# A change to a kernel

A Trainium2 kernel in raw Bass. Each change is traced through the code before it is run; then its result is given, and at the end why.

## The inputs

From the reference program:

~~~python
D_MODEL = 1024
BATCH = 1
SEQ = 128
DEPTH = 2
DEC_BATCH = 1
DEC_SEQ = 256
PAST_LEN = 128
GRID_W = 64
EPS = 1e-6
N_MOD = 6
POOL_GROUPS = 4
POOL_WINDOWS = (2, 4, 8, 16)
POOL_DIM = D_MODEL // 2
POOL_GROUP_DIM = POOL_DIM // POOL_GROUPS
ATT_HEADS = 4
ATT_QK_DIM = 64
ATT_V_DIM = 2 * ATT_QK_DIM
ATT_QK_TOTAL = ATT_HEADS * 2 * ATT_QK_DIM
ATT_DIM = ATT_HEADS * ATT_V_DIM
ROPE_BASE = 10000.0
Q_BLOCK = 128
SSD_DIM = D_MODEL // 2
SSD_HEAD_DIM = 64
SSD_HEADS = SSD_DIM // SSD_HEAD_DIM
SSD_GROUPS = 2
SSD_STATE = 128
SSD_CONV_W = 3
SSD_CHUNK = 128
SSD_XBC_DIM = SSD_DIM + 2 * SSD_GROUPS * SSD_STATE
MIX_DIM = POOL_DIM + ATT_DIM + SSD_DIM
IN_SIZES = (POOL_DIM, ATT_QK_TOTAL, ATT_QK_TOTAL, ATT_DIM, SSD_DIM, SSD_XBC_DIM, 2 * SSD_HEADS)
IN_DIM = sum(IN_SIZES)
FFN_DIM = ((8 * D_MODEL // 3 + 127) // 128) * 128
FFN_CONV_W = 3
kernel_name = 'hybrid_flow_prefix_trunk'
~~~

The reference program's inputs, by name, type and shape:

~~~text
x_prompt: float32 [1, 128, 1024]
x_sample: float32 [1, 256, 1024]
c: float32 [1, 1024]
cache_attn_k: float32 [1, 2, 128, 4, 2, 64]
cache_attn_v: float32 [1, 2, 128, 4, 128]
state_ssd: float32 [1, 2, 2, 8, 64, 128]
c_ctx: float32 [1024]
w_mod: float32 [2, 1024, 6144]
b_mod: float32 [2, 6144]
norm1_g: float32 [2, 1024]
w_in: float32 [2, 1024, 3600]
pool_w: float32 [2, 4, 128, 128]
pool_scale: float32 [2, 512]
att_lambda: float32 [2, 4, 64]
att_subln_g: float32 [2, 128]
ssd_conv_w: float32 [2, 3, 1024]
ssd_conv_b: float32 [2, 1024]
ssd_dt_bias: float32 [2, 2, 8]
ssd_A_log: float32 [2, 2, 8]
ssd_D: float32 [2, 8]
ssd_norm_g: float32 [2, 512]
w_gate: float32 [2, 1024, 3072]
b_gate: float32 [2, 3072]
w_branch: float32 [2, 1536, 1024]
w_out: float32 [2, 1024, 1024]
norm2_g: float32 [2, 1024]
ffn_w_up: float32 [2, 1024, 5632]
ffn_conv_w: float32 [2, 3, 5632]
ffn_conv_b: float32 [2, 5632]
ffn_w_down: float32 [2, 2816, 1024]
final_norm_g: float32 [1024]
~~~

## The kernel

This version passes the check below. Parts that the changes do not touch are left out, as marked.

~~~python
from contextlib import ExitStack
import numpy as np
import concourse.bass as bass
from concourse import mybir
F32 = mybir.dt.float32
F32R = mybir.dt.float32r
ALU = mybir.AluOpType
ACT = mybir.ActivationFunctionType
AX = mybir.AxisListType
P = 128
D = 1024
KT = D // P
DEPTH = 2
# ... lines 14 to 17 left out
T = CTX0 + SEQ
# ... lines 19 to 21 left out
NCH = 3
# ... lines 23 to 25 left out
SSD_H, SSD_P, SSD_G = 8, 64, 2
# ... lines 27 to 31 left out
FT = FFN // P
NEG = -1e30
TINY = 1e-37
XBC, UU, QQ, KK, VV, ZZ, GATE, BRANCH, OUT, UP, DOWN = (
# ... lines 36 to 52 left out
U_OF = {u: i for i, u in enumerate(UNITS)}
# ... lines 54 to 58 left out
MODT = 6 * KT
MOD_HEAD = 2 * KT
MOD_G2 = 5 * KT
PE_SCALE = (2, 4, 6)
# ... lines 63 to 65 left out
DOWN0 = U_OF[(DOWN, 0, 0)]
PREP = DOWN0 + MOD_HEAD + 2
MIX0 = U_OF[(ZZ, 0, 0)]
UU0, BRANCH0, OUT0 = U_OF[(UU, 0, 0)], U_OF[(BRANCH, 0, 0)], U_OF[(OUT, 0, 0)]
# ... lines 70 to 105 left out
def mod_places():
# ... lines 107 to 109 left out
    for l in range(DEPTH):
        units += [(l, u) for u in FRONT if u not in ROTATED] + [(l, u) for u in (*LATE, *OUT_MODS)]
        units += [(l, UP0 + 5 * i + 7) for i in range(MODT - MOD_G2)]
        if l + 1 < DEPTH:
            units += [(l, DOWN0 + i) for i in range(MOD_HEAD + 2) if i not in (8, 17)]
# ... lines 115 to 120 left out
MOD_NO = {lu: i for i, lu in enumerate(MODS)}
# ... lines 122 to 134 left out
for _u, (_k, _j, _c) in enumerate(UNITS):
    COLS[_u] = P * (DOWN_CUTS[_c][1] - DOWN_CUTS[_c][0]) if _k == DOWN else P * KT
PAR = {}
# ... lines 138 to 145 left out
TAB = {}
# ... lines 147 to 152 left out
TAB_FIRST = TAB["le"][0]
NATT = HEADS * NCH
NY = NCH * SSD_G
# ... lines 156 to 162 stand in the diff
POOLING = (UU0 + 4, UU0 + 6, UU0 + 9, UU0 + 12)
Y_SLOTS = 2
SLOT_RMS = SLOT_Y + Y_SLOTS * NY + 1
# ... lines 166 to 168 left out
SLOT_SPLIT = U_OF[(GATE, 23, 0)] - MIX0
SLOT_RUNS = 5
ROW_SLOTS = (SLOT_Y - 2,) + tuple(SLOT_Y + Y_SLOTS * y + 1 for y in range(NY - 1))
def scan_task(s, lag=0):
    y_, rest = divmod(s - lag - SLOT_Y, Y_SLOTS)
    return y_ if rest == 0 and 0 <= y_ < NY else None
def norm_number(l, nth):
    return 2 * l + nth - 1
def count(l, per, i):
    return l * per + i + 1
class Steps:
    def __init__(self, eng, sem):
        self.eng, self.sem, self.n = eng, sem, 0
# ... lines 182 to 185 left out
def tables():
    t = np.zeros((P, NTAB), np.float32)
    def put(name, a):
        at, n = TAB[name]
        t[:, at:at + n] = a
# ... lines 191 to 210 left out
    for g, w in enumerate(WINDOWS):
# ... lines 212 to 220 left out
def build(nc, wstream, whead, par, bias, tab, xs, xp, cvec, cvec_rows, kc, vc, st0, fng, y, newk, newv, news):
    ctx = ExitStack()
    with ctx:
        def sb(name, shape, dt=F32, where=ctx):
            return where.enter_context(nc.sbuf_tensor(name, shape, dt))
        def sem(name):
            return ctx.enter_context(nc.semaphore(name))
# ... lines 228 to 234 left out
        with ExitStack() as a:
# ... lines 236 to 240 left out
        with ExitStack() as a:
# ... lines 242 to 244 left out
        with ExitStack() as a:
            ah = sb("ah", [P, FT, T], F32R, where=a)
            al = sb("al", [P, FT, T], F32R, where=a)
        with ExitStack() as a:
            junk_front = sb("junk_front", [P, 2, D], where=a)
        with ExitStack() as a:
            sb("under_late", [P, LATE_TILE * T], where=a)
# ... lines 252 to 257 stand in the diff
            qt = sb("qt", [P, HEADS, T], where=a)
            kt_ = sb("kt", [P, HEADS, PAST + T], where=a)
            vv = sb("vv", [P, 4, 4 * P], where=a)
            pr = sb("pr", [P, 2, 2, PAST + LAT], where=a)
            at_ = sb("at", [P, 2, PAST + LAT], where=a)
        with ExitStack() as a:
            xt = sb("xt", [P, NCH, 4 * P], where=a)
            bg = sb("bg", [P, NCH, 4 * P], where=a)
            hst = sb("hst", [P, 4, 4 * P], where=a)
            xw = sb("xw", [P, 4 * P], where=a)
            with ExitStack() as b:
# ... lines 269 to 272 left out
        with ExitStack() as a:
            junk_ffn = sb("junk_ffn", [P, 2, D], where=a)
            with ExitStack() as b:
                wt = sb("wt", [P, NWT, KT, P], where=b)
            sq0 = sb("sq0", [P, KT, T], where=a)
            cpad = sb("cpad", [P, KT, 32], where=a)
# ... lines 279 to 284 stand in the diff
            crow = sb("crow", [P, 2, D], where=a)
        sb("mixer_region", [P, 2 * KT * T + 2 * D])
        with ExitStack() as a:
            ada = sb("ada", [P, NCH, 2, 32], where=a)
            runs = sb("runs", [P, P], where=a)
        cv = sb("cv", [P, 2, T])
        th = sb("th", [P, 2, T])
        with ExitStack() as a:
# ... lines 293 to 319 left out
        with ExitStack() as a:
# ... lines 321 to 324 left out
        wdc = sb("wdc", [P, 48])
# ... lines 326 to 331 left out
        misc = ctx.enter_context(nc.psum_tensor("misc", [P, 512], F32))
        mix5 = ctx.enter_context(nc.psum_tensor("mix5", [P, 512], F32))
# ... lines 334 to 340 stand in the diff
        SUM_BANKS = (misc, mix5)
        row_banks = (rowf, rowb)
        ring = [cv[:, 0, :], cv[:, 1, :], th[:, 0, :], th[:, 1, :]]
        def prm_(name, i=0, n=1):
            at = PAR[name][0] + i
            return prm[:, at:at + n]
        wdt = prm_("wdt", 0, KT * 16).rearrange("p (k c) -> p k c", k=KT)
        def tab_(name):
            at, n = TAB[name]
            return tb[:, at:at + n]
# ... lines 351 to 376 left out
        unit_used = sem("unit_used")
# ... lines 378 to 401 left out
        h_lo = sem("h_lo")
# ... lines 403 to 415 left out
        qk_in = sem("qk_in")
# ... lines 417 to 419 left out
        z_done = sem("z_done")
# ... lines 421 to 443 left out
        xt_done = sem("xt_done")
        xt_in = sem("xt_in")
# ... lines 446 to 451 stand in the diff
        m_done = sem("m_done")
        y_done = sem("y_done")
# ... lines 454 to 463 left out
        st_out = sem("st_out")
# ... lines 465 to 471 left out
        SP_N1, SP_OP, SP_OT, SP_Z, SP_MG, SP_N2, SP_FF = 0, 8, 12, 16, 20, 28, 36
        NSPLIT = SP_FF + FT
# ... lines 474 to 484 left out
        def group_read(eng, l, g):
            kind, j = GROUPS[g]
            s_, per, i = {XBC: (cv_done, NCONV, j), UP: (cv_done, NCONV, 8 + j), UU: (u_in, 4, j), QQ: (qk_in, 8, j),
                          KK: (qk_in, 8, HEADS + j), VV: (v_in, NCH, j), ZZ: (z_done, 4, j), GATE: (g_done, 24, j),
# ... lines 489 to 544 left out
        def _(pool):
            step = Steps(pool, pool_step)
            nc.gpsimd.memset(cpad[:, :, :], 0.0).then_inc(zeroed, 1)
            def sum_square(j, n):
# ... lines 549 to 551 left out
                if j == 0:
                    nc.gpsimd.tensor_copy(sqa[:, :], th[:, 0, :]).then_inc(sq_sum, 1)
                else:
                    pool.wait_ge(sq_sum, POOLED_SQ * n + j)
                    nc.gpsimd.tensor_tensor(sqa[:, :], sqa[:, :], th[:, j % 2, :], ALU.add).then_inc(sq_sum, 1)
# ... lines 557 to 604 left out
            def load_rows(l, y_):
                c, g = divmod(y_, 2)
                if y_:
                    pool.wait_ge(d_done, count(l, NY, y_ - 1))
                    if y_ <= 4:
                        pool.wait_ge(eb_done, count(l, 4, y_ - 1))
                else:
                    pool.wait_ge(runs_out, 16 * (l + 1))
                for d, bank in enumerate(row_banks):
                    r0 = 32 * c + SSD_H * d + 4 * g
                    row = runs_dram[l, r0:r0 + 4, :].rearrange("h t -> (h t)")
                    pool.dma_start(bank[:, :], row.partition_broadcast(P)).then_inc(rows_in[d], 16)
            pool.wait_ge(head_done, KT // 2)
            pool.dma_start(fg[:, :], fng).then_inc(fg_in, 16)
# ... lines 619 to 631 stand in the diff
                        lo(l, u + AHEAD)
                    if u == 4:
                        clear_pads(l)
                    if u in POOLING:
                        pooling(l, POOLING.index(u))
                    if u == MIX0 + 8:
# ... lines 638 to 641 left out
                    if u == MIX0 + SLOT_RUNS:
                        put_runs(l)
                    if u - MIX0 in ROW_SLOTS:
                        load_rows(l, ROW_SLOTS.index(u - MIX0))
                    if u == MIX0 + NATT + 2:
                        pool.wait_ge(av_done, count(l, NATT, NATT - 1))
                        pool.wait_ge(k_out, 16 * (l + 1))
# ... lines 649 to 658 stand in the diff
                            nc.gpsimd.tensor_tensor(rst[:, 2 * g, :], rst[:, 2 * g, :], rst[:, 2 * g + 1, :], ALU.add) \
                                .then_inc(zsq_sum, 1)
                    if BRANCH0 + 5 <= u < BRANCH0 + 9:
                        for j in (2 * (u - BRANCH0 - 5), 2 * (u - BRANCH0 - 5) + 1):
# ... lines 663 to 669 left out
                    if OUT0 <= u < UP0:
                        if u == OUT0:
                            pool.wait_ge(misc_done, count(l, NMISC, 0))
                        sum_square(u - OUT0, norm_number(l, 1))
                    if u == DOWN0 + 2 and l + 1 < DEPTH:
                        pool.wait_ge(h_full, count(l, NFULL, NFULL - 1))
                        load_params(l + 1)
                    if u >= DOWN0 and UNITS[u][2] == 2:
                        if u == DOWN0 + 2:
# ... lines 679 to 683 left out
            pool.wait_ge(st_out, 32 * DEPTH)
# ... lines 685 to 687 left out
        def _(pe):
            mm = nc.tensor.matmul
            def mean_squares(l, i):
# ... lines 691 to 696 left out
                for (a0, a1), bank in zip(SEGS, SUM_BANKS):
                    mm(bank[:, a0:a1], ones, th[:, (KT - 2) % 2, a0:a1], start=False, stop=False)
                pe.wait_ge(sq_last, 2 * n + 1)
                mm(mz[:, A0:A1], ones, th[:, (KT - 1) % 2, A0:A1], start=False, stop=True).then_inc(sum_half, 1)
                pe.wait_ge(sq_last, 2 * n + 2)
                mm(mix5[:, B0:B1], ones, th[:, (KT - 1) % 2, B0:B1], start=False, stop=True).then_inc(misc_done, 1)
            def fill_gap():
                for _ in range(GAP_PRODUCTS):
                    mm(mix6[:, 0:T], ident, tb[:, 0:T], start=True, stop=True)
            def conditioning_rows():
                for v in range(2):
                    for k in range(KT):
                        last = mm(acc[2 * v + k // 4][:, P * (k % 4):P * (k % 4) + P],
                                  cpad[:, k, v:v + 1].to_broadcast([P, P]), ident, start=True, stop=True)
# ... lines 711 to 734 left out
            def scale_products(j):
                p = j // 2
                n, at = PE_SCALE.index(j), P * head_slots(p).index(KT + j)
# ... lines 738 to 750 left out
            def first_joint():
# ... lines 752 to 759 left out
                def tile(k, between=None):
# ... lines 761 to 763 left out
                    pe.wait_ge(h_hi, count(0, NSPLIT, SP_N1 + k))
# ... lines 765 to 768 left out
                    pe.wait_ge(h_lo, count(0, NSPLIT, SP_N1 + k))
# ... lines 770 to 789 left out
                pe.wait_ge(h_hi, count(0, NSPLIT, SP_N1 + k - 1))
                high_products(k - 1, 0)
                pe.wait_ge(h_lo, count(0, NSPLIT, SP_N1 + k - 1))
                low_product(k - 1, 0)
                pe.wait_ge(h_hi, count(0, NSPLIT, SP_N1 + k))
                high_products(k, 0)
                pe.wait_ge(h_lo, count(0, NSPLIT, SP_N1 + k))
# ... lines 797 to 816 left out
            def unit(l, u):
# ... lines 818 to 836 left out
                elif kind == BRANCH:
                    b = j // KT
                    src = ((hh, hl, 0), (hh, hl, 4), (osh, osl, 0))[b]
                    for jj in range(2):
                        g = G_OF[(BRANCH, j + jj)]
                        bank = open_bank(g)
                        for k in range(4):
                            if jj == 0 and j % KT == 0:
                                pe.wait_ge(h_lo, count(l, NSPLIT, (SP_OP, SP_OT, SP_Z)[b] + k))
# ... lines 846 to 850 left out
                elif kind == DOWN:
# ... lines 852 to 854 left out
                    for k in range(k0, k1):
                        if j == 0:
                            pe.wait_ge(h_lo, count(l, NSPLIT, SP_FF + k))
                        w1, w2 = blk(k - k0)
                        last = three(bank[:, 0:T], w1, w2, ah[:, k, :], al[:, k, :], k == 0, k == FT - 1)
                else:
# ... lines 861 to 865 left out
                    for k in range(KT - len(late)):
                        if first is not None:
                            pe.wait_ge(h_lo, count(l, NSPLIT, first + k))
                        w1, w2 = blk(k)
                        last = three(bank[:, 0:T], w1, w2, srch[:, k, :], srcl[:, k, :], k == 0, k == KT - 1)
                    for k in late:
                        pe.wait_ge(h_hi, count(l, NSPLIT, first + k))
# ... lines 873 to 875 left out
                    for k in late:
                        pe.wait_ge(h_lo, count(l, NSPLIT, first + k))
                        last = mm(bank[:, 0:T], blk(k)[0], srcl[:, k, :], start=False, stop=(k == KT - 1))
                last.then_inc(unit_used, 1)
            def joint(l, u0, split0):
# ... lines 881 to 894 left out
                for k in range(KT - 2):
                    pe.wait_ge(h_hi, count(l, NSPLIT, split0 + k))
# ... lines 897 to 900 left out
                    pe.wait_ge(h_lo, count(l, NSPLIT, split0 + k))
# ... lines 902 to 905 left out
                pe.wait_ge(h_lo, count(l, NSPLIT, split0 + KT - 2))
                product(0, KT - 2)
                pe.wait_ge(h_hi, count(l, NSPLIT, split0 + KT - 1))
# ... lines 909 to 911 left out
                pe.wait_ge(h_lo, count(l, NSPLIT, split0 + KT - 1))
# ... lines 913 to 945 left out
            def scores(l, i):
# ... lines 947 to 954 left out
                for m_, bank in enumerate((mix5, mix6)):
# ... lines 956 to 959 left out
            def transposes(l, i):
# ... lines 961 to 966 left out
                for b in range(n):
                    last = nc.tensor.transpose(mix7[:, P * b:P * b + P], pr[:, i % 2, 0, P * b:P * b + P], ident)
                last.then_inc(tr_done, 1)
            def values(l, i):
# ... lines 971 to 978 left out
                for b, v in enumerate(tiles):
# ... lines 980 to 982 left out
            def chunk(l, c):
# ... lines 984 to 991 left out
                for g in range(2):
                    nc.tensor.transpose(mix6[:, P * g:P * g + P], xbc[:, 4 + g, tok], ident)
                for g in range(2):
                    last = mm(mix6[:, P * (2 + g):P * (3 + g)], xbc[:, 4 + g, tok], xbc[:, 6 + g, tok],
                              start=True, stop=True)
# ... lines 997 to 1018 stand in the diff
                    hs = slice(SSD_P * h, SSD_P * h + SSD_P)
                    ms = slice(P * i, P * i + P)
                    if n == 0:
                        return xt[:, c, hs], ee[:, 0, ms]
# ... lines 1023 to 1025 left out
                for i0 in (0, 2):
                    for n in range(nt):
                        for i in (i0, i0 + 1):
                            out = mix7[64 * (i % 2):64 * (i % 2) + 64, P * (i // 2):P * (i // 2) + P]
# ... lines 1030 to 1032 left out
            def mixers(l, s):
# ... lines 1034 to 1053 left out
                    chunk(l, s - SLOT_X)
                if SLOT_A <= s < SLOT_A + HEADS:
                    h = s - SLOT_A
# ... lines 1057 to 1063 stand in the diff
                if s == SLOT_RMS + 1:
                    misc_turn(l, M_SSD)
                    pe.wait_ge(xt_in, count(l, NCH, NCH - 1))
                    for g, bank in enumerate(SUM_BANKS):
# ... lines 1068 to 1077 left out
            for l in range(DEPTH):
                if l:
                    mean_squares(l, 0)
                    fill_gap()
                for u in range(NU):
# ... lines 1083 to 1089 stand in the diff
                        unit(l, u)
                    if MIX0 <= u <= MIX0 + SLOT_RMS + 1:
                        mixers(l, u - MIX0)
            mean_squares(DEPTH, 0)
        @block.scalar
        def _(act):
# ... lines 1096 to 1098 left out
            def hi(l, u):
                act.wait_ge(raw_in[raw_slot(u)], raw_value(l, u))
                if l * NU + u in BEHIND:
                    s = (l * NU + u) % NHL
                    act.wait_ge(joint_left, BEHIND.index(l * NU + u) + 1)
                    af(wh[:, s, 0:LEFT], raw[:, raw_slot(u), 0:LEFT], ACT.Copy).then_inc(hi_left, 1)
                    act.wait_ge(unit_used, l * NU + u - NHL + 1)
                    af(wh[:, s, LEFT:D], raw[:, raw_slot(u), LEFT:D], ACT.Copy).then_inc(hi_done, 1)
# ... lines 1107 to 1110 left out
                af(wh[:, s, 0:n], raw[:, raw_slot(u), 0:n], ACT.Copy).then_inc(hi_done, 1)
# ... lines 1112 to 1127 left out
            def high(l, full, dst, src):
                if full is not None:
                    act.wait_ge(h_full, count(l, NFULL, full))
                af(dst, src, ACT.Copy).then_inc(h_hi, 1)
# ... lines 1132 to 1135 left out
            def affine(b, scale, shift0, j):
                for v, (a0, a1) in enumerate(SEGS):
# ... lines 1138 to 1140 left out
            def transposed(j):
# ... lines 1142 to 1144 left out
                for half in range(2):
                    act.wait_ge(wt_done, 2 * n + half + 1)
                    af(wt[:, n % NWT, 4 * half:4 * half + 4, :].rearrange("p k c -> p (k c)"), wt_bank[half],
                       ACT.Copy).then_inc(wt_in, 1)
            def head_part(p):
# ... lines 1150 to 1153 left out
                af(part[:, 0:n], mix6[:, 0:n], ACT.Copy).then_inc(part_in, 1)
            def first_high(j):
                b = ring[j % 4]
                if j in DVE_AFFINE:
                    act.wait_ge(affine_done, DVE_AFFINE.index(j) + 1)
# ... lines 1159 to 1178 left out
            def prescale(l, nth):
                scale = sc2 if nth else sc1
                act.wait_ge(scale_ready, KT // 2 + 2 * l + nth)
                if nth:
                    act.wait_ge(h_lo, count(l, NSPLIT, SP_MG + KT - 1))
                else:
                    act.wait_ge(h_lo, count(l - 1, NSPLIT, NSPLIT - 1))
# ... lines 1186 to 1207 left out
            def params(l):
# ... lines 1209 to 1212 left out
                af(wd[:, :, 0:16], wdt, ACT.Copy).then_inc(wd_hi, 1)
# ... lines 1214 to 1219 left out
            def square(n, j):
# ... lines 1221 to 1223 left out
                af(th[:, j % 2, :], x[:, j, :], ACT.Square).then_inc(sq_done, 1)
            def evac(l, g):
# ... lines 1226 to 1228 left out
                if kind in (XBC, UP):
# ... lines 1230 to 1233 left out
                    if kind == XBC and j < 2 or kind == UP and j < 2:
                        act.wait_ge(h_lo, count(l, NSPLIT, (SP_N1 if kind == XBC else SP_N2) + KT - 1))
                    elif kind == UP and b_ == 1:
                        act.wait_ge(h_lo, count(l, NSPLIT, SP_FF + j // 2 - 1))
# ... lines 1238 to 1241 left out
                elif kind == UU:
                    act.wait_ge(pads, l + 1)
                    af(ut[:, j, ULAT:ULAT + LAT], bank[:, 0:LAT], ACT.Copy)
                    af(ut[:, j, UCTX:UCTX + SEQ], bank[:, CTX0:T], ACT.Copy).then_inc(u_in, 1)
                elif kind in (QQ, KK):
                    dst = qt[:, j, :] if kind == QQ else kt_[:, j, PAST:PAST + T]
                    af(dst, bank[:, 0:T], ACT.Copy).then_inc(qk_in, 1)
                elif kind == VV:
                    af(vv[:, 1 + j, :], bank[:, :], ACT.Copy).then_inc(v_in, 1)
                elif kind == ZZ:
                    if j < 2:
                        act.wait_ge(cv_out, count(l, 8 + FT, 7))
                    else:
                        act.wait_ge(z_done, count(l, 4, j - 2))
                    af(th[:, j % 2, :], bank[:, 0:T], ACT.Tanh, scale=0.5).then_inc(z_tanh, 1)
# ... lines 1257 to 1262 left out
            def conv_silu(l, g):
                kind, j = GROUPS[g]
                n = j if kind == XBC else 8 + j
                if kind == XBC or kind == UP and j % 2 == 0:
# ... lines 1267 to 1270 left out
                    af(th[:, b_, :], cv[:, b_, :], ACT.Tanh).then_inc(cv_tanh, 1)
            def probabilities(l, i):
# ... lines 1273 to 1277 left out
                for m_, bank in enumerate((mix5, mix6)):
# ... lines 1279 to 1281 left out
            def mixers(l, s):
                if 1 <= s < NATT + 1:
# ... lines 1284 to 1288 left out
                    af(at_[:, i % 2, 0:n], mix7[:, 0:n], ACT.Copy).then_inc(at_done, 1)
                if 2 <= s < NATT + 2:
# ... lines 1291 to 1295 left out
                    af(ot[:, h, CHUNK0[t]:CHUNK0[t] + P], mix5[:, 3 * P:4 * P], ACT.Copy).then_inc(o_done, 1)
                if s < NATT:
                    probabilities(l, s)
                if s == 0:
                    act.wait_ge(misc_done, count(l, NMISC, M_DT))
                    af(dtc[0:32, :], mz[0:32, :], ACT.Copy).then_inc(dt_in, 1)
# ... lines 1302 to 1315 left out
                if SLOT_X <= s < SLOT_X + NCH:
                    c = s - SLOT_X
                    act.wait_ge(xt_done, count(l, NCH, c))
                    af(xt[:, c, :], mix5[:, :], ACT.Copy)
                    af(bg[:, c, :], mix6[:, :], ACT.Copy).then_inc(xt_in, 1)
                if SLOT_A <= s < SLOT_A + HEADS:
# ... lines 1322 to 1327 left out
                    af(rst[:, h, :], mz, ACT.Copy).then_inc(att_ss, 1)
                    if h == HEADS - 1:
# ... lines 1330 to 1340 stand in the diff
                        if y_:
                            act.wait_ge(y_done, count(l, NY, y_ - 1))
                        else:
                            act.wait_ge(on_done, l + 1)
                        for d, bank in enumerate(row_banks):
                            act.wait_ge(rows_in[d], 16 * count(l, NY, y_))
                            last = af(eb[:, d, :], bank[:, :], ACT.Exp)
                        last.then_inc(eb_done, 1)
                    act.wait_ge(d_done, count(l, NY, y_))
# ... lines 1350 to 1355 left out
                if s == SLOT_RMS + 1:
                    act.preload_act_table_set(LN_EXP)
                    for g, bank in enumerate(SUM_BANKS):
# ... lines 1359 to 1371 left out
            for l in range(DEPTH):
# ... lines 1373 to 1382 left out
                for u in range(NU):
                    if u == UP0:
                        inv_rms(l, M_N2, D)
                        norm(l, 1)
                    if u == ROWS_FFN:
# ... lines 1388 to 1393 stand in the diff
                        ahead(l, u)
# ... lines 1395 to 1400 stand in the diff
                        if GROUPS[g][0] in (XBC, UU, QQ, KK, VV, ZZ, GATE, UP):
                            evac(l, g)
                    if u == MIX0 + SLOT_SPLIT:
# ... lines 1404 to 1406 left out
                            high(l, None, hh[:, i, :], ut[:, i, 0:T])
                    if joint_place(u) in (0, 1):
# ... lines 1409 to 1414 stand in the diff
                            conv_silu(l, g)
                            if kind == UP and j % 2:
                                high(l, F_FF + j // 2, ah[:, j // 2, :], cv[:, 1, :])
                        if kind in (OUT, DOWN):
                            if j < KT - 1:
                                square(2 * l + (kind == DOWN), j)
                            if kind == DOWN and l + 1 == DEPTH and j < KT - 1:
# ... lines 1422 to 1424 left out
                                af(yt[:, j, :], x[:, j, :], ACT.Copy, scale=fg[:, j:j + 1]).then_inc(y_scaled, 1)
# ... lines 1426 to 1429 left out
                        if kind == BRANCH and j >= 2 * KT:
                            high(l, F_MG + j - 2 * KT, mh[:, j - 2 * KT, :], cv[:, j % 2, :])
                    if MIX0 <= u <= MIX0 + SLOT_RMS + 1:
                        s = u - MIX0
# ... lines 1434 to 1446 left out
        def _(dve):
            ts, tt, stt = nc.vector.tensor_scalar, nc.vector.tensor_tensor, nc.vector.scalar_tensor_tensor
            step = Steps(dve, dve_step)
            def lo(l, u):
                if u in POOL_LO:
                    return
                if l * NU + u in BEHIND:
                    s = (l * NU + u) % NHL
                    dve.wait_ge(hi_left, BEHIND.index(l * NU + u) + 1)
                    tt(wl[:, s, 0:LEFT], raw[:, raw_slot(u), 0:LEFT], wh[:, s, 0:LEFT].bitcast(F32), ALU.subtract)
                    dve.wait_ge(hi_done, count(l, NU, u))
                    tt(wl[:, s, LEFT:D], raw[:, raw_slot(u), LEFT:D], wh[:, s, LEFT:D].bitcast(F32),
# ... lines 1459 to 1462 left out
                tt(wl[:, s, 0:n], raw[:, raw_slot(u), 0:n], wh[:, s, 0:n].bitcast(F32), ALU.subtract).then_inc(lo_done, 1)
            def low(l, i, dst, src, high_):
                dve.wait_ge(h_hi, count(l, NSPLIT, i))
                tt(dst, src, high_.bitcast(F32), ALU.subtract).then_inc(h_lo, 1)
# ... lines 1467 to 1470 left out
            def norm(l, nth):
                split0, shift0 = (SP_N2, 3 * KT) if nth else (SP_N1, 0)
                def full(j):
                    if j < 2:
                        dve.wait_ge(prescaled, 2 * norm_number(l, nth) + j + 1)
                        if j == 0:
                            dve.wait_ge(rs_half, norm_number(l, nth) + 1)
                            tt(ring[0][:, A0:A1], ring[0][:, A0:A1], rs[:, A0:A1], ALU.mult).then_inc(full_half, 1)
                            dve.wait_ge(rs_ready, 2 * l + nth + 1)
                            tt(ring[0][:, B0:B1], ring[0][:, B0:B1], rs[:, B0:B1], ALU.mult).then_inc(h_full, 1)
                            return
                        tt(ring[j], ring[j], rs[:, :], ALU.mult).then_inc(h_full, 1)
                        return
                    if j >= 4:
                        dve.wait_ge(h_lo, count(l, NSPLIT, split0 + j - 4))
                    tt(ring[j % 4], x[:, j, :], rs[:, :], ALU.mult).then_inc(h_full, 1)
                def low_tile(j):
# ... lines 1488 to 1490 left out
                    dve.wait_ge(h_hi, count(l, NSPLIT, split0 + j))
# ... lines 1492 to 1494 left out
                    last.then_inc(h_lo, 1)
# ... lines 1496 to 1502 left out
            def first_full(j):
                if j >= 4:
                    dve.wait_ge(h_lo, count(0, NSPLIT, SP_N1 + j - 4))
                tt(ring[j % 4], x[:, j, :], rs[:, :], ALU.mult).then_inc(h_full, 1)
# ... lines 1507 to 1533 left out
            def summed(lb, t0, t1):
                at = MODT * lb
# ... lines 1536 to 1542 left out
            def norm1_weight(l):
                at = DEPTH * MODT + l * KT
# ... lines 1545 to 1604 left out
            def conv_result(l, g):
# ... lines 1606 to 1614 left out
                else:
                    dve.wait_ge(cv_out, count(l, 8 + FT, 8 + j // 2))
                    dve.wait_ge(cv_done, count(l, NCONV, 8 + j))
                    tt(cv[:, 1, :], th[:, 0, :], cv[:, 1, :], ALU.mult).then_inc(h_full, 1)
            def rotate(l, kind, j):
# ... lines 1620 to 1626 left out
                tt(dst, dst, b, ALU.add).then_inc(qk_done, 1)
            def branch(l, g):
# ... lines 1629 to 1638 left out
                if b == 2:
                    dve.wait_ge(gb_done, count(l, 24, j))
                    dve.wait_ge(mg_done, count(l, KT, jj))
                    if jj >= 2:
                        dve.wait_ge(h_hi, count(l, NSPLIT, SP_MG + jj - 2))
                    tt(cv[:, j % 2, :], gates[:, jj, :], gates[:, j, :], ALU.add).then_inc(h_full, 1)
                    low_merged.append(jj)
            def update(l, g):
# ... lines 1647 to 1649 left out
                for v, (a0, a1) in enumerate(SEGS):
# ... lines 1651 to 1661 left out
                    tt(th[:, j % 2, a0:a1], x[:, j, a0:a1], x[:, j, a0:a1], ALU.mult).then_inc(sq_last, 1)
                if j < KT - 1:
                    last.then_inc(x_new, 1)
            def softmax_max(l, i):
# ... lines 1666 to 1668 left out
                step.then(nc.vector.reduce_max(mxb[:, i % 2, 1:2], mix6[:, 0:nk], AX.X))
# ... lines 1670 to 1672 left out
            def softmax_mix(l, i):
# ... lines 1674 to 1676 left out
                step.then(tt(rcp[:, 2:3], rcp[:, 1:2], nlam[:, :], ALU.mult))
                p0, p1 = pr[:, i % 2, 0, 0:nk], pr[:, i % 2, 1, 0:nk]
                step.then(ts(p1, p1, rcp[:, 2:3], None, ALU.mult))
                stt(out=p0, in0=p0, scalar=rcp[:, 0:1], in1=p1, op0=ALU.mult, op1=ALU.add).then_inc(a_done, 1)
            def weighted(l, k):
# ... lines 1682 to 1697 stand in the diff
                             hst[:, d, :].rearrange("p (h q) -> p h q", h=SSD_H),
                             tot.unsqueeze(2).to_broadcast([P, SSD_H, SSD_P]), ALU.mult))
                tt(hst[:, 2 + k, :], hst[:, 2 + k, :], mix7[:, :], ALU.add).then_inc(st_done, 1)
            def decays(l, y_):
                c, g = divmod(y_, 2)
                if y_:
                    dve.wait_ge(y_done, count(l, NY, y_ - 1))
                else:
                    dve.wait_ge(on_done, l + 1)
                n = NCH * SSD_H
                for d, bank in enumerate(row_banks):
                    dve.wait_ge(rows_in[d], 16 * count(l, NY, y_))
                    for i in range(4):
                        col = n * d + SSD_H * c + 4 * g + i
# ... lines 1712 to 1714 left out
            def matrices(l, y_):
                c, g = divmod(y_, 2)
                if c < 2:
                    dve.wait_ge(eb_done, count(l, 4, y_))
                for d in range(2 if c < 2 else 0):
                    e3 = eb[:, d, :].rearrange("p (i t) -> p i t", i=4)
                    tt(e3, e3, xbc[:, 6 + g, CHUNK0[c]:CHUNK0[c] + P].unsqueeze(1).to_broadcast([P, 4, P]), ALU.mult)
                dve.wait_ge(e_done, count(l, NY, y_))
                step.then(tt(ee[:, 0, :], ee[:, 0, :], ee[:, 1, :], ALU.add))
                m3 = ee[:, 0, :].rearrange("p (i t) -> p i t", i=4)
                tt(m3, m3, bg[:, c, P * (2 + g):P * (3 + g)].unsqueeze(1).to_broadcast([P, 4, P]),
                   ALU.mult).then_inc(m_done, 1)
            def gate_z(l, y_):
# ... lines 1728 to 1735 stand in the diff
                                  in1=mix7[:, P * i:P * i + P], op0=ALU.mult, op1=ALU.add))
                for i in range(2):
                    t_ = 2 * g + i
                    last = stt(out=zz[:, t_, tok], in0=cv[:, 0, P * i:P * i + P], scalar=0.5, in1=zz[:, t_, tok],
                               op0=ALU.mult, op1=ALU.mult)
                last.then_inc(yz_done, 1)
            def mixers_a(l, s):
                if s < NATT:
                    softmax_max(l, s)
                if s == 1:
                    dve.wait_ge(misc_done, count(l, NMISC, M_DTT))
                    step.then(tt(dtv[:, :].rearrange("p (c h) -> p c h", c=NCH),
                                 mz[:, 0:48].rearrange("p (c h) -> p c h", c=NCH),
                                 prm_("dtb", 0, 16).unsqueeze(1).to_broadcast([P, NCH, 16]), ALU.add))
                    stt(out=dte[:, :], in0=dtv[:, :], scalar=-1.0, in1=dtv[:, :], op0=ALU.mult, op1=ALU.min) \
                        .then_inc(dt_raw, 1)
                if s == 3:
                    dve.wait_ge(misc_done, count(l, NMISC, M_SM))
                    n = NCH * SSD_H
# ... lines 1755 to 1760 left out
                    for d in range(2):
                        last = tt(sm[:, 2 * n + n * d:3 * n + n * d].rearrange("p (c h) -> p c h", c=NCH), total[:, d],
# ... lines 1763 to 1768 left out
                if s == SLOT_SPLIT:
                    for i in range(4):
                        low(l, SP_OP + i, hl[:, i, :], ut[:, i, 0:T], hh[:, i, :])
                if scan_task(s, Y_SLOTS) is not None:
# ... lines 1773 to 1779 stand in the diff
                    dve.wait_ge(ors_done, l + 1)
                    for h in range(HEADS):
                        last = stt(out=ot[:, h, :], in0=ot[:, h, :], scalar=sg[:, 0:1], in1=rst[:, h, :], op0=ALU.mult,
# ... lines 1783 to 1786 left out
            def exponents(l):
                dve.wait_ge(ln_done, l + 1)
                for d in range(2):
                    last = tt(nac[:, 24 * d:24 * d + 24].rearrange("p (c h) -> p c h", c=NCH),
                              dte[:, :].rearrange("p (c h) -> p c h", c=NCH)[:, :, SSD_H * d:SSD_H * d + SSD_H],
                              sm[:, 24 * d:24 * d + 24].rearrange("p (c h) -> p c h", c=NCH), ALU.subtract)
                step.then(last)
            def chunk_weights(l):
                dve.wait_ge(ede_done, l + 1)
                for d in range(2):
                    last = tt(wdc[:, 24 * d:24 * d + 24].rearrange("p (c h) -> p c h", c=NCH),
                              dtt[:, :].rearrange("p (c h) -> p c h", c=NCH)[:, :, SSD_H * d:SSD_H * d + SSD_H],
                              ede[:, 24 * d:24 * d + 24].rearrange("p (c h) -> p c h", c=NCH), ALU.mult)
                last.then_inc(wdc_done, 1)
            def mixers_b(l, s):
                if s < NATT:
                    softmax_mix(l, s)
                if s in ROTATE_SLOTS:
                    i = ROTATE_SLOTS.index(s)
                    rotate(l, (QQ, KK)[i % 2], i // 2 + 1)
                if s == 2:
# ... lines 1808 to 1810 left out
                    stt(out=adt[:, :].rearrange("p (c h) -> p c h", c=NCH), in0=dtt[:, :].rearrange("p (c h) -> p c h", c=NCH),
                        scalar=-1.0, in1=eal[:, :].unsqueeze(1).to_broadcast([P, NCH, 16]), op0=ALU.mult,
# ... lines 1813 to 1816 left out
                    for d in range(2):
                        at = slice(SSD_H * d, SSD_H * d + SSD_H)
                        last = nc.vector.tensor_copy(ada[:, :, d, at], a3[:, :, at])
# ... lines 1820 to 1843 left out
            for l in range(DEPTH):
# ... lines 1845 to 1882 left out
                for u in range(NU):
# ... lines 1884 to 1896 left out
                    for g in done:
# ... lines 1898 to 1900 left out
                        if GROUPS[g][0] == BRANCH:
                            branch(l, g)
                            if u == MIX0 + SLOT_RMS + 2 and g == done[0]:
                                scan_lows(l, 2)
                    if MIX0 <= u <= MIX0 + SLOT_RMS + 1:
                        mixers_a(l, u - MIX0)
# ... lines 1907 to 1911 left out
                    for g in done:
                        kind, j = GROUPS[g]
                        if kind in (XBC, UP):
                            conv_result(l, g)
                            if kind == UP and j % 2:
                                low(l, SP_FF + j // 2, al[:, j // 2, :], cv[:, 1, :], ah[:, j // 2, :])
                        if kind in (QQ, KK) and j == 0:
                            rotate(l, kind, 0)
                        if kind == ZZ:
                            dve.wait_ge(z_tanh, count(l, 4, j))
                            stt(out=zz[:, j, :], in0=th[:, j % 2, :], scalar=1.0, in1=acc[g % BANKS][:, 0:T],
                                op0=ALU.add, op1=ALU.mult).then_inc(z_done, 1)
                        if kind in (OUT, DOWN):
                            update(l, g)
                    while low_merged:
                        jj = low_merged.pop(0)
                        low(l, SP_MG + jj, ml[:, jj, :], cv[:, jj % 2, :], mh[:, jj, :])
                    if MIX0 <= u <= MIX0 + SLOT_RMS + 1:
# ... lines 1930 to 1935 stand in the diff
                        rows_silu(2 * l + 2, crow, junk_front)
                    modulation(l, u)
                    if u == MIX0 - 1:
# ... lines 1939 to 1949 left out
            for i in range(Y_PAIRS):
                dve.wait_ge(y_scaled, 2 * i + 2)
                b = yt[:, 2 * i:2 * i + 2, :]
                tt(b, b, rs[:, :].unsqueeze(1).to_broadcast([P, 2, T]), ALU.mult).then_inc(y_ready, 1)
# ... lines 1954 to 1986 left out
def kernel(**inputs):
# ... lines 1988 to 1995 left out
    for l in range(DEPTH):
# ... lines 1997 to 2010 left out
        for name, a in cols.items():
            at, n = PAR[name]
# ... lines 2013 to 2056 left out
~~~

## The check

Each version is built for the chip and then run in the instruction-level simulator with its race detector on. The run must end, and the outputs must be finite and agree with the reference within bounds. A version can fail by a data race, a semaphore race, a deadlock, NaN or inf, wrong values, a read of memory that it has not written, or a refusal by the build. The simulator fills memory that was never written with NaN and refuses most reads of bytes that still belong to an earlier tile. The race detector takes semaphore waits and drains, with what follows from them, as order. Queue order serves between TensorE's matmuls and transposes, except in the row-tile case below; on another engine it does not order a compute instruction's write after an earlier compute instruction's read, whatever the distance. It also counts as data races, when nothing orders them, two engines on one PSUM bank and 32-partition quadrant, reads included; two matmuls from different row tiles of one tiling mode into one bank and quadrant; and two Pool instructions in which different Q7 cores both read or both write the same 16 partitions, the cores being counted from each operand's start partition. A wait on an engine's compute instruction covers its earlier compute instructions. Most reads of SBUF or PSUM bytes last written under another tensor's name are refused, padding included.

## Change 1, to the kernel above

~~~diff
--- before.py
+++ after.py
@@ -156,7 +156,8 @@
 NMISC = 15
 NCONV = 8 + 2 * FT
 M_DT, M_DTT, M_SM, M_PW, M_ATT, M_SSD, M_N2 = 1, 2, 3, 4, 8, 12, 14
-S_TASKS = ((0, 0), (1, 1), (2, 0), (2, 1))
+S_TASKS = ((0, 0), (1, 1))
+ENDS_KEEP, ENDS_WEIGH, ENDS_COPY, ENDS_OUT = BRANCH0 + 7, (OUT0, OUT0 + 1), DOWN0 + 3, DOWN0 + 6
 ROTATE_SLOTS = (0, 1, 2, 3, 5, 6)
 SLOT_PW, SLOT_X, SLOT_A, SLOT_S, SLOT_Y = 4, 14, 15, 17, 19
 SLOT_WDC = 7
@@ -252,6 +253,10 @@
             junk_late = sb("junk_late", [P, 2, D], where=a)
             crow_late = sb("crow_late", [P, 2, D], where=a)
         with ExitStack() as a:
+            sb("under_ends", [P, 36 * T], where=a)
+            bge = sb("bge", [P, 2 * P], where=a)
+            xwe = sb("xwe", [P, 2, 4 * P], where=a)
+        with ExitStack() as a:
             head = sb("head", [P, MOD_HEAD, P * KT], where=a)
         sb("main_region", [P, 24 * T + 8 * T + 4 * T + 4 * UW + HEADS * T])
         with ExitStack() as a:
@@ -279,6 +284,7 @@
             part = sb("part", [P, 4 * P], where=a)
         with ExitStack() as a:
             yt = sb("yt", [P, KT, T], where=a)
+            ends = sb("ends", [P, 2, 4 * P], where=a)
         with ExitStack() as a:
             mh = sb("mh", [P, KT, T], F32R, where=a)
             ml = sb("ml", [P, KT, T], F32R, where=a)
@@ -334,7 +340,6 @@
         mix6 = ctx.enter_context(nc.psum_tensor("mix6", [P, 512], F32))
         mix7 = ctx.enter_context(nc.psum_tensor("mix7", [P, 512], F32))
         dtc = gates[:, 13, :]
-        end_state = [b[:, :, :].rearrange("p a t -> p (a t)")[:, 0:4 * P] for b in (th, cv)]
         head_bank = [(mix7, mix5)[p % 2][:, 8 * (p // 2):8 * (p // 2) + 8] for p in range(KT // 2)]
         wt_bank = (acc[3], misc[:, :])
         mz = misc[:, 0:T]
@@ -446,6 +451,10 @@
         xw_done = sem("xw_done")
         cst_done = sem("cst_done")
         st_done = sem("st_done")
+        xk_done = sem("xk_done")
+        xwe_done = sem("xwe_done")
+        ends_done = sem("ends_done")
+        ends_kept = sem("ends_kept")
         d_done = sem("d_done")
         e_done = sem("e_done")
         eb_done = sem("eb_done")
@@ -619,13 +628,13 @@
             for l in range(DEPTH):
                 if l:
                     pool.wait_ge(mod_used, sum(lu[0] < l for lu in MODS))
+                    pool.wait_ge(st_out, 32 * l)
                 else:
                     pool.wait_ge(h_lo, SP_N1 + KT)
                 load_cache(l)
                 for u in range(NU):
                     if u == OUT0:
                         pool.wait_ge(mod_used, sum(lu < (l, OUT0) for lu in MODS))
-                        pool.wait_ge(st_out, 32 * (l + 1))
                         pool.wait_ge(gb_done, count(l, 24, 23))
                         pool.dma_start(crow[:, :, :], cvec_rows).then_inc(crow_in, 16)
                     if u + AHEAD in POOL_LO:
@@ -649,10 +658,10 @@
                         pool.wait_ge(v_out, 16 * (l + 1))
                         for d in range(2):
                             pool.dma_start(hst[:, d, :], st0[l, d]).then_inc(state_in, 16)
-                    if u in (MIX0 + SLOT_S + 2, MIX0 + SLOT_S + 3):
-                        k = u - MIX0 - SLOT_S - 2
-                        pool.wait_ge(st_done, count(l, 4, 2 + k))
-                        pool.dma_start(news[l, k], end_state[k]).then_inc(st_out, 16)
+                    if u == ENDS_OUT:
+                        for d in range(2):
+                            pool.wait_ge(ends_kept, count(l, 2, d))
+                            pool.dma_start(news[l, d], ends[:, d, :]).then_inc(st_out, 16)
                     if u == MIX0 + SLOT_RMS:
                         for g in range(2):
                             pool.wait_ge(zsq_done, 2 * l + g + 1)
@@ -997,22 +1006,29 @@
                 last.then_inc(xt_done, 1)
             def chunk_state(l, k):
                 c, d = S_TASKS[k]
-                pe.wait_ge(xw_done, count(l, 4, k))
+                pe.wait_ge(xw_done, count(l, 2, k))
                 if k:
-                    pe.wait_ge(st_done, count(l, 4, k - 1))
+                    pe.wait_ge(st_done, count(l, 2, k - 1))
                 else:
                     pe.wait_ge(at_done, count(l, NATT, NATT - 1))
                 for g in range(2):
                     last = mm(mix7[:, 2 * P * g:2 * P * g + 2 * P], bg[:, c, P * g:P * g + P],
                               xw[:, 2 * P * g:2 * P * g + 2 * P], start=True, stop=True)
                 last.then_inc(cst_done, 1)
+            def end_states(l):
+                pe.wait_ge(xwe_done, 2 * (l + 1))
+                for d, bank in enumerate((mix6, mix7)):
+                    for g in range(2):
+                        last = mm(bank[:, 2 * P * g:2 * P * g + 2 * P], bge[:, P * g:P * g + P],
+                                  xwe[:, d, 2 * P * g:2 * P * g + 2 * P], start=True, stop=True)
+                    last.then_inc(ends_done, 1)
             def scan_out(l, y_):
                 c, g = divmod(y_, 2)
                 pe.wait_ge(m_done, count(l, NY, y_))
                 if y_:
                     pe.wait_ge(yz_done, count(l, NY, y_ - 1))
                 else:
-                    pe.wait_ge(st_done, count(l, 4, 3))
+                    pe.wait_ge(st_done, count(l, 2, 1))
                     pe.wait_ge(state_in, 32 * (l + 1))
                 def term(i, n):
                     h = 4 * g + i
@@ -1057,7 +1073,7 @@
                     misc_turn(l, M_ATT + h)
                     pe.wait_ge(osq_done, l + 1)
                     mm(mz, ones, rst[:, h, :], start=True, stop=True).then_inc(misc_done, 1)
-                if SLOT_S <= s < SLOT_S + 4:
+                if SLOT_S <= s < SLOT_S + 2:
                     chunk_state(l, s - SLOT_S)
                 if scan_task(s, Y_SLOTS) is not None:
                     scan_out(l, scan_task(s, Y_SLOTS))
@@ -1083,7 +1099,7 @@
                     if u in (0, UP0):
                         if u:
                             mean_squares(l, M_N2)
-                            fill_gap()
+                            end_states(l)
                         if l or u:
                             joint(l, u, SP_N2 if u else SP_N1)
                     elif u not in (1, 2, UP0 + 1, UP0 + 2):
@@ -1330,11 +1346,6 @@
                         act.wait_ge(att_ss, count(l, HEADS, h))
                         step.then(af(rst[:, :, :], rst[:, :, :], ACT.Ln, bias=eps, scale=1.0 / P))
                         af(rst[:, :, :], rst[:, :, :], ACT.Exp, scale=-0.5).then_inc(ors_done, 1)
-                if SLOT_S + 2 <= s < SLOT_S + 4:
-                    k = s - SLOT_S
-                    act.wait_ge(cst_done, count(l, 4, k))
-                    act.wait_ge(z_done, count(l, 4, 3))
-                    af(end_state[k - 2], mix7[:, :], ACT.Copy).then_inc(st_done, 1)
                 if scan_task(s) is not None:
                     y_ = scan_task(s)
                     if y_ // 2 < 2:
@@ -1388,6 +1399,10 @@
                         row_tanh(2 * l + 2, crow, junk_front)
                     if u == PREP and l + 1 < DEPTH:
                         params(l + 1)
+                    if ENDS_COPY <= u < ENDS_COPY + 2:
+                        d = u - ENDS_COPY
+                        act.wait_ge(ends_done, count(l, 2, d))
+                        af(ends[:, d, :], (mix6, mix7)[d][:, :], ACT.Copy).then_inc(ends_kept, 1)
                     if UNITS[u] in ((OUT, 4, 0), (DOWN, 4, 2)):
                         act.preload_act_table_set(LN_EXP)
                     if joint_place(u) == 0:
@@ -1395,6 +1410,8 @@
                     if u == 0:
                         if l == 0:
                             params(0)
+                        else:
+                            act.wait_ge(st_out, 32 * l)
                         act.wait_ge(par_ready, l + 1)
                     done = done_after(u)
                     for g in done:
@@ -1409,6 +1426,10 @@
                         ahead(l, u + 1)
                     if joint_place(u) is None:
                         ahead(l, u)
+                    if u == ENDS_KEEP:
+                        act.wait_ge(h_lo, count(l, NSPLIT, SP_OP + 3))
+                        af(bge[:, :], bg[:, 2, 0:2 * P], ACT.Copy)
+                        af(xwe[:, 1, :], xt[:, 2, :], ACT.Copy).then_inc(xk_done, 1)
                     for g in done:
                         kind, j = GROUPS[g]
                         if kind in (XBC, UP):
@@ -1682,16 +1703,23 @@
                 c, d = S_TASKS[k]
                 dve.wait_ge(xt_in, count(l, NCH, c))
                 if k:
-                    dve.wait_ge(cst_done, count(l, 4, k - 1))
+                    dve.wait_ge(cst_done, count(l, 2, k - 1))
                 else:
                     dve.wait_ge(wdc_done, l + 1)
                 n = NCH * SSD_H
                 w_ = wdc[:, n * d + SSD_H * c:n * d + SSD_H * c + SSD_H]
                 tt(xw[:, :].rearrange("p (h q) -> p h q", h=SSD_H), xt[:, c, :].rearrange("p (h q) -> p h q", h=SSD_H),
                    w_.unsqueeze(2).to_broadcast([P, SSD_H, SSD_P]), ALU.mult).then_inc(xw_done, 1)
+            def weighted_end(l, d):
+                dve.wait_ge(xk_done, l + 1)
+                at = (NCH * d + 2) * SSD_H
+                if d:
+                    dve.wait_ge(xwe_done, 2 * l + 1)
+                tt(xwe[:, d, :].rearrange("p (h q) -> p h q", h=SSD_H), xwe[:, 1, :].rearrange("p (h q) -> p h q", h=SSD_H),
+                   wdc[:, at:at + SSD_H].unsqueeze(2).to_broadcast([P, SSD_H, SSD_P]), ALU.mult).then_inc(xwe_done, 1)
             def enter_state(l, k):
                 c, d = S_TASKS[k]
-                dve.wait_ge(cst_done, count(l, 4, k))
+                dve.wait_ge(cst_done, count(l, 2, k))
                 dve.wait_ge(state_in, 32 * (l + 1))
                 tot = ede[:, 48 + 16 * c + SSD_H * d:48 + 16 * c + SSD_H * d + SSD_H]
                 step.then(tt(hst[:, 2 + k, :].rearrange("p (h q) -> p h q", h=SSD_H),
@@ -1728,8 +1756,6 @@
                 c, g = divmod(y_, 2)
                 tok = slice(CHUNK0[c], CHUNK0[c] + P)
                 dve.wait_ge(y_done, count(l, NY, y_))
-                if y_ == 0:
-                    dve.wait_ge(st_out, 32 * (l + 1))
                 for i in range(2):
                     t_ = 2 * g + i
                     step.then(stt(out=cv[:, 0, P * i:P * i + P], in0=xbc[:, t_, tok], scalar=prm_("ssdD", t_),
@@ -1773,7 +1799,7 @@
                     gate_z(l, scan_task(s, Y_SLOTS))
                 if SLOT_S <= s < SLOT_S + 2:
                     enter_state(l, s - SLOT_S)
-                if SLOT_S - 1 <= s < SLOT_S + 3:
+                if SLOT_S - 1 <= s < SLOT_S + 1:
                     weighted(l, s - SLOT_S + 1)
                 if s == SLOT_A + HEADS:
                     exponents(l)
@@ -1930,6 +1956,8 @@
                         mixers_b(l, u - MIX0)
                     if updates(u) or last_merged:
                         ahead(l, u)
+                    if u in ENDS_WEIGH:
+                        weighted_end(l, ENDS_WEIGH.index(u))
                     if u == LATE_ROWS - 1:
                         rows_silu(2 * l + 1, crow_late, junk_late)
                     if u == ROWS_FFN:
~~~

### Trace

**Step 1. The hunks, in order.**
- Constants: `S_TASKS` falls from 4 to 2; `ENDS_KEEP`=BRANCH0+7, `ENDS_WEIGH`=OUT0 and OUT0+1, `ENDS_COPY`=DOWN0+3, `ENDS_OUT`=DOWN0+6.
- SBUF: `bge` (256 words) and `xwe` (1024) sit 36·T into the main region; `ends` (1024) sits behind `yt` in the mixer region.
- `end_state` over `th`/`cv` is gone; `xk_done`, `xwe_done`, `ends_done`, `ends_kept` are new.
- Pool: the `st_out` wait moves from OUT0 to the next layer's start, and the `news` DMAs move to DOWN0+6.
- PE: the counts of `xw_done`, `st_done` and `cst_done` use 2 per layer; `end_states` writes mix6/mix7 at UP0 in place of `fill_gap`.
- ACT: the copies from mix7 go; the keep copies, the end copies and a layer-1 `st_out` wait come.
- DVE: `weighted_end` comes, the `st_out` wait in `gate_z` goes, and `weighted` runs for k=0,1 only.

**Step 2. Do the renumbered counts meet?** In layer l, `weighted` runs at s=16,17 and gives `xw_done` 2l+1, 2l+2. `chunk_state` at s=17,18 waits for those and gives `cst_done` 2l+1, 2l+2. `enter_state` at s=17,18 gives `st_done` 2l+1, 2l+2. PE task 1 waits `st_done` 2l+1, from DVE at s=17. At s=17 DVE does `enter_state(0)` and then `weighted(1)`, both needing, of the renumbered counts, only `cst_done` 2l+1. `scan_out` for y=0, at s=21, waits `st_done` 2l+2, after the last DVE read of mix7. No old count of 4 remains in the changed places.

**Step 3. Which waits went with the removed blocks?** `weighted` for c=2 carried `xt_in` count 3. Does DVE now read `bg[:, 2, ...]` unguarded in `matrices(4)`? It waits `e_done` for y=4, which gates the decay exponentials in `ee`; the ACT line that increments it is left out, but its task runs at s≥27, after the ACT copies at s=16. A wait on an engine's compute instruction covers its earlier compute instructions. PE then has `m_done`, and `xt_in` is waited for explicitly at SLOT_RMS+1.

The ACT waits on `cst_done` and `z_done` protected the copies into `th` and `cv`, which are gone. The `st_out` waits in `gate_z` and at OUT0 protected DMA reads of `cv`/`th`, also gone. Is the first write of `cv[:, 0, ...]` in `gate_z` otherwise ordered after DVE's own earlier reads? It follows `y_done`, which PE gives after `m_done`, which DVE gives after those reads.

**Step 4. Mixer region before the keep.** Offsets in words: `xt` 0..1536, `bg` 1536..3072, `hst` from 3072; `mh` with T=384 is 0..3072 and `ml` starts at 3072. `xt[:, 2]` is 1024..1536, in mh tiles 2 and 3; `bg[:, 2, 0:256]` is 2560..2816, in tiles 6 and 7. Is `mh` written before the keep? `mh` belongs to BRANCH groups j≥16. A unit holds two groups, so those are units BRANCH0+8 onward (the three sources are taken in blocks of 8), and the keep at BRANCH0+7 stands before that iteration's group loop.

Queue order does not put a later ACT write after the ACT read. For `mh[:, 2]`, ACT waits `h_full`, which DVE gives after `h_hi` of `SP_MG + 0`. That is an ACT increment from `mh[:, 0]`, issued after the keep, so the chain covers both copies. Tiles 0 and 1 (0..768) miss `xt[:, 2]`.

**Step 5. Destination of the keep.** The main region is 24T+8T+4T, then 4·UW, then 4T, so 36T is the start of the 4·UW part, consistent with `ut`. The 1280 words fit in it if UW≥320; ut must hold at least the 384 columns plus pads. Last use of `ut`: the high copies and `low(l, SP_OP + i, hl, ut...)`. The keep waits `h_lo` for `SP_OP + 3`, closing both. The allocation of `osh` and the value of `LATE_TILE`, which places the late rows, are left out and stay unjudged.

`ah`/`al` take 44T from the same base, so 36T is al tile 14. `al[:, 14]` is written at UP j=29, far after `end_states` at UP0; DVE reaches it only through later PE groups. At the next layer `ut` is rewritten after `al`, so nothing reaches back.

**Step 6. `weighted_end`.** d=0 waits `xk_done` l+1, reads `xwe[:, 1]`, writes `xwe[:, 0]`. d=1 waits `xwe_done` 2l+1 and then multiplies in place, so the write follows the first read. Weights: at=(3d+2)·8, i.e. 16 and 40, equal to the old n·d+8c with n=24, c=2. `wdc` is a separate unscoped tensor, its `wdc_done` wait taken in `weighted(0)`. PE's wait for 2(l+1) also covers `bge`, since `xk_done` follows that copy.

**Step 7. PSUM.** `end_states` writes mix6 (d=0) and mix7 (d=1), two 256-column F32 products each with `start=True`. The Trainium skill's PSUM page states that a first matmul clears the bits of its bank, not the data; neither product accumulates, so the first half survives. Last mix7 reader: DVE `gate_z`, before `xwe_done`. Mix6 was read by DVE and by ACT's `bg` copies, both covered through `xwe_done`. ACT reads at DOWN0+3 and +4 after `ends_done` 2l+1, 2l+2. Could `fill_gap` at layer 1 hit mix6 during ACT's read? `mean_squares(1, 0)` waits on the squares of the last DOWN tiles, issued on ACT after the reads. No printed UP or DOWN line uses these banks.

**Step 8. `ends`.** It spans 3072..4096, over `ml` tiles 0 to 2. PE reads `ml` for OUT; by DOWN0+3 ACT has waited on later PE groups. `yt` ends at 3072 and `crow` starts at 6144, so neither touches it. In layer 1 the cache load overwrites it through `kt`/`vv`; Pool waits `st_out` 32 before `load_cache`, and ACT waits 32 at u=0 before it evacuates. The totals are 32 per layer, every wait asks for a full total, and layer 1's increments come only after ACT passed its wait. The order d=0, d=1 matches the old `news[l, k]`.

**Step 9. Deadlock?** ACT at BRANCH0+7 needs DVE's split work near MIX0+27. DVE at OUT0 needs that ACT copy. PE at UP0 needs DVE at OUT0+1. Pool at DOWN0+6 needs ACT at DOWN0+4. Every edge points backwards.

**Step 10. Weighing.** No step reached a failure. The riskiest access is the late read of `xt[:, 2]` and `bg[:, 2]` shortly before `mh` takes their bytes; `dve.wait_ge(h_hi, count(l, NSPLIT, SP_MG + jj - 2))` closes it. What remains is the hidden layout around 36T. A pass is expected.

Verdict before the run: it passes the check (chance of passing: 82 in 100).

### Result

The version passed the check. It also gave the right result on a Trainium2 chip.

## Why change 1 passed

A near version failed with a data race:

~~~text
RaceCondition: Single-core race (core 0)
WRITE(kt) without proper synchronization with prior op READ(ends) that updates st_out to 16, but this WRITE only waited on st_out >= 0. The prior op is SDMA packets on SWDGE queue 0 (qPoolDynamic) engines 0,1,2,3,4,5,6,7,8,9,10,11,12,13,14,15 (#23 on engine 0).
Prior Instruction I-970 :  PL DMACopy wait:S[ends_kept]>=1 out=[dt.float32@out_news_dram_set:[[512, 128], [1, 512]]] in=[dt.float32@ends_set:[[1024, 128], [1, 512]]] queue=qPoolDynamic mode=Copy oob_is_err=True cce_op=AluOpType.bypass single_packet=False ant_dge_precooked=False  update:S[st_out]+=16
[cut]
~~~

From that version to this one:

~~~diff
--- before.py
+++ after.py
@@ -629,4 +629,5 @@
                 if l:
                     pool.wait_ge(mod_used, sum(lu[0] < l for lu in MODS))
+                    pool.wait_ge(st_out, 32 * l)
                 else:
                     pool.wait_ge(h_lo, SP_N1 + KT)
@@ -1410,4 +1411,6 @@
                         if l == 0:
                             params(0)
+                        else:
+                            act.wait_ge(st_out, 32 * l)
                         act.wait_ge(par_ready, l + 1)
                     done = done_after(u)
~~~

The easiest place to break was the reuse of the bytes of `ends` across layers. `ends` starts after `yt`, at word 3072 of the mixer region. With T=384, `kt` spans words 1536 to 3584, so `ends[:, 0, :]` (3072 to 3584) covers exactly `kt_[:, 3, :]`; `vv` covers `ends[:, 1, :]`.

Layer 0's `pool.dma_start(news[l, d], ends[:, d, :])` reads those bytes at `ENDS_OUT`. Layer 1's first writes over them are the cache load on the Pool queue and ACT's `af(dst, bank[:, 0:T], ACT.Copy)` into `kt_`. The DMA page states that DMAs on one queue are not ordered and that the completion semaphore is the order. That page's case is a read after a write; the message holds a write after a DMA's read to the same semaphore.

The near version's message pairs I-970 (`ends_kept`>=1, so layer 0, d=0) with a write of `kt` that waited on `st_out >= 0`. The two versions differ only in `pool.wait_ge(st_out, 32 * l)` before `load_cache(l)` and `act.wait_ge(st_out, 32 * l)` at u=0. For l=1 both ask for 32, which is both DMAs' full 16. The part of the message shown does not name the writing instruction; ACT's copy needs an order too.

The trace in hindsight. Step 8 decided it: it named `kt`/`vv` over `ends` and both `st_out` waits, and its numbers hold on recount (3072..4096, 32 per layer). One detail is false: step 7 puts the squares of the last DOWN tiles on ACT, but ACT squares only `j < KT - 1`, and the last tile's square is DVE's, with `sq_last`; ACT's square of tile KT-2 still comes after its reads. Step 10 picked the `xt`/`bg` keep as riskiest; its closing chain also holds, but the near run points at step 8's bytes. Step 9's "near MIX0+27" rests on a unit order that is left out. Step 7's claim about layer 1's `fill_gap` rests on left-out lines of `mean_squares`, and step 5's `osh` and late rows were left unjudged. The pass settles these for the simulator, and the chip run gave right values.

When a DMA's source buffer moves to bytes that the next layer reuses, compute which tensors overlay it and check that each engine or other queue writing them is ordered after the DMA's completion.
